# A change to a kernel

A Trainium2 kernel in raw Bass. Each change is traced through the code before it is run; then its result is given, and at the end why.

## The inputs

From the reference program:

~~~python
D_MODEL = 1024
BATCH = 1
SEQ = 1024
DEPTH = 1
DEC_BATCH = 8
DEC_SEQ = 8
PAST_LEN = 1024
PAGE_SIZE = 128
SB_HEADS = 8
SB_HEAD_DIM = 64
SB_WIDTH = SB_HEADS * SB_HEAD_DIM
Q_BLOCK = 128
SB_BIAS_INIT = -6.0
SSM_INNER = D_MODEL
SSM_HEAD_DIM = 64
SSM_HEADS = SSM_INNER // SSM_HEAD_DIM
SSM_GROUPS = 2
SSM_STATE = 128
CONV_WIDTH = 4
SSM_CHUNK = 128
CONV_DIM = SSM_INNER + 2 * SSM_GROUPS * SSM_STATE
PEER_HEADS = 8
PEER_KEYS = 128
PEER_EXPERTS = PEER_KEYS * PEER_KEYS
PEER_KEY_DIM = 256
PEER_TOPK = 16
PEER_TOKEN_BLOCK = 128
EPS = 1e-6
IN_SPLIT_SIZES = (SB_WIDTH, SB_WIDTH, SB_WIDTH, SSM_INNER, CONV_DIM, SSM_HEADS, D_MODEL, D_MODEL)
IN_PROJ_COLS = 3 * SB_WIDTH + SSM_INNER + CONV_DIM + SSM_HEADS + 2 * D_MODEL
kernel_name = 'hybrid_stickbreak_ssd_peer_decode_step'
~~~

The reference program's inputs, by name, type and shape:

~~~text
x_prompt: float32 [1, 1024, 1024]
x_sample: float32 [8, 8, 1024]
cache_k: float32 [1, 80, 128, 8, 64]
cache_v: float32 [1, 80, 128, 8, 64]
state_conv: float32 [1, 8, 3, 1536]
state_ssm: float32 [1, 8, 16, 64, 128]
page_table: int32 [8, 8]
c_prompt: float32 [1, 1024]
c_sample: float32 [8, 1024]
norm1_w: float32 [1, 1024]
norm2_w: float32 [1, 1024]
w_ada: float32 [1, 1024, 6144]
b_ada: float32 [1, 6144]
w_in: float32 [1, 1024, 6160]
sb_bias: float32 [1, 8]
conv_w: float32 [1, 4, 1536]
conv_b: float32 [1, 1536]
dt_bias: float32 [1, 16]
a_log: float32 [1, 16]
d_skip: float32 [1, 16]
ssm_norm_w: float32 [1, 1024]
w_br_attn: float32 [1, 512, 1024]
w_br_ssm: float32 [1, 1024, 1024]
w_out: float32 [1, 1024, 1024]
peer_w_query: float32 [1, 1024, 2048]
peer_keys1: float32 [1, 128, 128]
peer_keys2: float32 [1, 128, 128]
peer_u: float32 [1, 16384, 1024]
peer_v: float32 [1, 16384, 1024]
norm_f_w: float32 [1024]
~~~

## The kernel

This version passes the check below. Parts that the changes do not touch are left out, as marked.

~~~python
from contextlib import ExitStack, contextmanager
import numpy as np
import concourse.bass as bass
from concourse import mybir
ALU = mybir.AluOpType
ACT = mybir.ActivationFunctionType
AX = mybir.AxisListType
F32 = mybir.dt.float32
F16 = mybir.dt.float16
I32 = mybir.dt.int32
U32 = mybir.dt.uint32
P = 128
D = 1024
KC = D // P
SEQ = 1024
NSEQ = 8
LS = 8
TS = NSEQ * LS
T = SEQ + TS
# ... lines 20 to 23 left out
SH, SP_ = 16, 64
NG, NST = 2, 128
# ... lines 26 to 32 left out
TILES = SEQ // P
# ... lines 34 to 50 left out
CH_Q, CH_K, CH_Z, CH_X, CH_G = 0, 4, 8, 16, 28
NCH = 44
RING = 4
MOD_FIRST = 2 * KC
NMOD = 6 * KC
C_ONE, C_NEG, C_NTRI, C_TRI, C_STRICT, C_ID, C_IOTA, C_BTRI, C_BSTRICT, C_SEQ, C_PAIR, C_TOK, C_SIDE = (
    0, 128, 256, 384, 512, 640, 768, 896, 960, 1024, 1032, 1096, 1098)
NCONST = 1100
W_N1, W_N2, W_NF, W_SSM, W_DSKIP, W_BADA, W_SB, W_CB, W_CW, W_DTB, W_AL = (
    0, 8, 16, 24, 32, 40, 88, 96, 108, 156, 172)
NPAR = 188
class Chain:
    def __init__(self, eng, sem, passed=None):
        self.eng, self.sem, self.passed, self.base, self.n = eng, sem, passed, 0, 0
    def mark(self, ins):
        self.n += 1
        ins.then_inc(self.sem, 1)
        return self.base + self.n
    def wait(self, count):
        self.eng.wait_ge(self.sem, count)
    def link(self, ins):
        self.wait(self.mark(ins))
# ... lines 73 to 76 left out
    def turns(self, i, count, per):
        start = self.base + self.n
        self.base, self.n = i * per + start, 0
        yield
        assert self.n == per, (self.n, per)
        self.base, self.n = start + count * per, 0
# ... lines 83 to 103 left out
def build(nc, a):
    with ExitStack() as top:
        taken = []
        def sem(name):
            taken.append(nc.alloc_semaphore(name=name))
            return taken[-1]
        def keep(name, shape, dt=F32):
            return top.enter_context(nc.sbuf_tensor(name, shape, dt))
        s = dict(
            const=keep("const", [P, NCONST]),
            par=keep("par", [P, NPAR]),
            mod=keep("mod", [P, 48, 1 + NSEQ]),
            h_top=keep("h_top", [P, 1]),
            cond_act=keep("cond_act", [P, KC, 1 + NSEQ]),
            h=keep("h", [P, KC, T]),
            rstd=keep("rstd", [P, T]),
            gain=keep("gain", [P, KC, 1 + NSEQ]),
# ... lines 121 to 129 stand in the diff
                nc.clear_and_free_semaphores(taken)
                taken.clear()
                nc.all_engine_barrier()
# ... lines 133 to 139 stand in the diff
        a["g"] = nc.dram_tensor("tmp_g", (NK, P, TD), F32, kind="Internal").ap()
        a["g_rows"] = nc.dram_tensor("tmp_g_rows", (NK, P, ROW_W), F32, kind="Internal").ap()
        s["row_v"], s["row_g"] = keep("row_v", [P, NROWS], U32), keep("row_g", [P, NROWS], U32)
        s["row_gate"] = keep("row_gate", [P, NROWS])
        with nc.sbuf_tensor("h_parts", [P, 2, KC, T], F16) as s["h16"], \
                nc.sbuf_tensor("u_chunks", [P, 4, KC, P], F32) as s["u"], \
                nc.sbuf_tensor("u_parts", [P, 2, 4, KC, P], F16) as s["u16"]:
# ... lines 147 to 153 left out
class Norm:
    def __init__(self, nc, sem, name, src, squares, s, psum, chunks=KC, rstd=None):
        self.nc, self.src, self.sq, self.s, self.psum, self.chunks = nc, src, squares, s, psum, chunks
# ... lines 157 to 162 left out
    def squares(self, act, loaded=None):
# ... lines 164 to 194 left out
def modulated(dve, link, s, src, dst, norm_w, shift, scale, scaled):
# ... lines 196 to 205 left out
    own = dst[:, :, SEQ:T].rearrange("p k (s l) -> p k s l", l=LS)
# ... lines 207 to 215 left out
    def __init__(self, nc, ctx, sem, name, a, s, first, count, ring, spare, step=STEP, also=()):
        self.a, self.s, self.first, self.count, self.ring = a, s, first, count, ring
        self.step, self.also = step, also
        fresh = ring - len(spare)
        own = ctx.enter_context(nc.sbuf_tensor(name + "_sweep", [P, fresh, KC * P], F32)) if fresh else None
# ... lines 221 to 239 left out
        self.s, self.ps = s, psum
# ... lines 241 to 246 left out
        self.found, self.turned, self.powered, self.spread, self.ready = (
            sem("tops_found"), sem("tops_turned"), sem("powered"), sem("scales_spread"), sem("scales_ready"))
# ... lines 249 to 252 left out
    def spread_out(self, pe, c):
        pe.wait_ge(self.powered, c + 1)
        pe.matmul(self.ps[:, P:P + 2 * self.N], self.s["const"][0:self.ROWS, C_ONE:C_ONE + P],
                  self.diag[:, :, :], start=True, stop=True).then_inc(self.spread, 1)
# ... lines 257 to 264 left out
        ident = self.s["const"][0:self.ROWS, C_ID:C_ID + self.N].unsqueeze(1)
# ... lines 266 to 274 left out
        mm = pe.matmul(bank, left(x), right(y), start=first and x == 0 and y == 0, stop=last and x == 1)
# ... lines 276 to 292 left out
        ring = ctx.enter_context(nc.sbuf_tensor("ada_ring", [P, MOD_FIRST, KC, P], F32))
        cond = ctx.enter_context(nc.sbuf_tensor("cond", [P, KC, N], F32))
        rows = ctx.enter_context(nc.sbuf_tensor("mod_rows", [N, MOD_FIRST, P], F32))
        cond_act = s["cond_act"]
        mod_ps = ctx.enter_context(nc.psum_tensor("mod_ps", [N, GROUPS, 512], F32))
# ... lines 298 to 301 left out
        ada_in = [sem(f"ada_in{g}") for g in range(GROUPS)]
        cond_ready = sem("cond_ready")
        mod_summed, rows_ready, mod_turned = sem("mod_summed"), sem("mod_rows_ready"), sem("mod_turned")
# ... lines 305 to 365 left out
        def sb(name, shape):
            return ctx.enter_context(nc.sbuf_tensor(name, shape, F32))
        ring = sb("in_ring", [P, RING, KC, P])
# ... lines 369 to 379 left out
        state = sb("state", [P, 12, NSEQ, CW - 1])
        tail = sb("tail", [P, 12, 1 + NSEQ, CW - 1])
        ps = ctx.enter_context(nc.psum_tensor("in_ps", [P, 2 * NS, 512], F32))
# ... lines 383 to 403 left out
        sweep = Sweep(nc, ctx, sem, "proj", a, s, 0, SWEPT, 2, [s["rstd"][:, 0:KC * P]])
# ... lines 405 to 644 left out
                    dve.tensor_tensor(s["dt_tok"][0:n, t, :], ps_dt[0:n, 0:SH],
                                      s["par"][0:n, W_DTB:W_DTB + SH], ALU.add).then_inc(dt_taken, 1)
# ... lines 647 to 649 left out
def attend_phase(nc, a, s, sem):
    with ExitStack() as ctx:
        def sb(name, shape):
            return ctx.enter_context(nc.sbuf_tensor(name, shape, F32))
# ... lines 654 to 677 left out
        z_rows = sb("z_rows", [P, NPAGE * PAGE])
# ... lines 679 to 711 left out
        const = s["const"]
# ... lines 713 to 730 left out
        with nc.Block() as block:
# ... lines 732 to 741 left out
                def load(h, u):
                    row = h * HD if isinstance(h, int) else bass.ds(h * HD, HD)
                    rows = slice(row, row + HD) if isinstance(h, int) else row
                    sp.dma_start(q[:, u, :], q_rows[rows, 0:SEQ]).then_inc(qk_in[u], 16)
                    sp.dma_start(k[:, u, :], k_rows[rows, 0:SEQ]).then_inc(qk_in[u], 16)
# ... lines 747 to 1015 left out
                    dve.tensor_copy(bias, s["par"][:, bass.ds(i * 2 + (u + W_SB), 1)] if not isinstance(i, int) else
                                    s["par"][:, i * 2 + u + W_SB:i * 2 + u + W_SB + 1]).then_inc(bias_in_v, 1)
# ... lines 1018 to 1072 left out
            def _(act):
# ... lines 1074 to 1100 left out
                def take_past(i):
# ... lines 1102 to 1104 left out
                    for g in range(2):
                        rows = slice(g * HD, (g + 1) * HD)
                        to = o_s[rows, at, :].rearrange("p o (x e l) -> p (o x) e l", e=2, l=LS)
                        ins = act.copy(to, src[rows, :, :, g * LS:(g + 1) * LS])
                    ins.then_inc(s_o_taken, 1)
                def sample(i, u, n):
                    first = isinstance(i, int) and u == 0
# ... lines 1112 to 1129 left out
                def head(i, u):
# ... lines 1131 to 1149 left out
                    def take(half, after):
                        act.wait_ge(pv_done, base + after)
                        rows = slice(half * HD, (half + 1) * HD)
                        act.copy(out[rows, u, :], os_[rows, :]).then_inc(o_taken, 1)
# ... lines 1154 to 1165 left out
                    for half in range(2):
                        cols = slice(half * HALF, (half + 1) * HALF)
                        act.dma_start(a["o"][bass.ds(at, HD) if not isinstance(i, int) else slice(at, at + HD), cols],
                                      out[half * HD:(half + 1) * HD, u, :]).then_inc(o_out[u], 16)
# ... lines 1170 to 1172 left out
def ssd_phase(nc, a, s, sem):
    with ExitStack() as ctx:
        def sb(name, shape):
            return ctx.enter_context(nc.sbuf_tensor(name, shape, F32))
        def ps(name, cols):
# ... lines 1178 to 1208 stand in the diff
        h0_in, st_out = [sem(f"h0_in{u}") for u in range(2)], [sem(f"st_out{u}") for u in range(2)]
        last_out = sem("last_out")
        own_b, s_free = sem("own_b"), sem("s_free")
        const, par = s["const"], s["par"]
        ident = const[:, C_ID:C_ID + P]
        h0 = sb("h0", [P, 2, D])
        bseq = sb("bseq", [P, 2, NG, NST])
# ... lines 1216 to 1222 stand in the diff
        mod_turned = sem("mod_rest_turned")
        h1 = sb("h1", [P, 2, D])
        def heads(t, g):
            return t[:, g * PER_G:(g + 1) * PER_G, :]
# ... lines 1227 to 1250 stand in the diff
                    if q >= 2:
# ... lines 1252 to 1259 left out
                    sp.wait_ge(st_out[u], 16 * (NSEQ // 2))
# ... lines 1261 to 1327 stand in the diff
                    pe.matmul(y_ps[rows:rows + SP_, c * P:c * P + n], xdt[0:n, h, :], seg[0:n, h, 0:n],
                              start=(c % 4 == 0), stop=True, skip_group_check=True)
                for q in range(NSEQ):
                    pe.wait_ge(h0_in[q % 2], 16 * (q // 2 + 1))
                    for h in range(SH):
                        rows, c = (h % 2) * SP_, h // 2
# ... lines 1334 to 1336 left out
                    if q == NSEQ - 1:
                        mm.then_inc(y_done, 1)
# ... lines 1339 to 1344 left out
                    mm.then_inc(st_done, 1)
            @block.scalar
            def _(act):
                act.wait_ge(dta_done, 1)
                for x in (s["dt_tok"][:, 0:TILES, :], s["dt_tok"][0:TS, TILES, :]):
                    act.activation(x, x, ACT.Exp)
                act.activation(neg_a[:, :], par[:, W_AL:W_AL + SH], ACT.Exp).then_inc(dt_act, 1)
                act.wait_ge(dt_act, 1)
# ... lines 1353 to 1371 stand in the diff
                link = Chain(dve, chain)
                dve.sem_inc(taken, 2)
                link.mark(dve.memset(st[:, :], 0.0))
                dve.tensor_copy(dta[:, 0:TILES, :], s["dt_tok"][:, 0:TILES, :])
                link.link(dve.tensor_copy(dta[0:TS, TILES, :], s["dt_tok"][0:TS, TILES, :]))
                dve.tensor_scalar(s["dt_tok"][:, 0:TILES, :], dta[:, 0:TILES, :], CLAMP, None, ALU.min)
                dve.tensor_scalar(s["dt_tok"][0:TS, TILES, :], dta[0:TS, TILES, :], CLAMP, None,
                                  ALU.min).then_inc(dta_done, 1)
                dve.wait_ge(dt_act, 2)
                for rows, t in ((P, slice(0, TILES)), (TS, slice(TILES, TILES + 1))):
                    dt = s["dt_tok"][0:rows, t, :]
                    link.link(dve.tensor_tensor(dt, dt, dta[0:rows, t, :], ALU.max))
                    w = neg_a[0:rows, :].unsqueeze(1).to_broadcast([rows, t.stop - t.start, SH])
                    link.link(dve.scalar_tensor_tensor(dta[0:rows, t, :], dt, -1.0, w, ALU.mult, ALU.mult))
# ... lines 1386 to 1483 stand in the diff
                    slot = q % 2
                    if q >= 2:
                        dve.wait_ge(st_done, TILES + q - 1)
# ... lines 1487 to 1490 left out
                    link.link(dve.tensor_tensor(
                        h1[:, slot, :].rearrange("p (h k) -> p h k", k=SP_),
                        h0[:, slot, :].rearrange("p (h k) -> p h k", k=SP_),
                        growth[:, :, q].unsqueeze(2).to_broadcast([P, SH, SP_]), ALU.mult))
# ... lines 1495 to 1501 stand in the diff
        n = ap.shape[-1]
        dve.scalar_tensor_tensor(dst[:, t0:t0 + n], ap, gate[:, 0:1], dst[:, t0:t0 + n], ALU.mult, ALU.add)
    own = dst[:, SEQ:T].rearrange("p (q l) -> p q l", l=LS)
# ... lines 1505 to 1507 left out
def merge_phase(nc, a, s, sem):
    with ExitStack() as ctx:
        def sb(name, shape):
            return ctx.enter_context(nc.sbuf_tensor(name, shape, F32))
# ... lines 1512 to 1518 left out
        ps = ctx.enter_context(nc.psum_tensor("merge_ps", [P, 2 * NS, 512], F32))
        o_in = sem("o_in")
        br_in = [sem(f"br_in{u}") for u in range(2)]
# ... lines 1522 to 1528 stand in the diff
        rstds = [s["rstd"], sb("rstd_group", [P, T])]
# ... lines 1530 to 1532 left out
        norm = Norm(nc, sem, "norm2", x, y, s, ps)
        EACH = 5
        sweep = Sweep(nc, ctx, sem, "merge", a, s, SWEPT, NK - SWEPT, EACH, [], 2 * EACH, range(2 * EH))
        with nc.Block() as block:
# ... lines 1537 to 1540 left out
            def _(sp):
                sp.dma_start(o[:, :, :], a["o"].rearrange("(c p) t -> p c t", p=P)).then_inc(o_in, 16)
                def branch(m, u):
                    sp.dma_start(wa[:, u, :, :], a["w_attn"][m]).then_inc(br_in[u], 16)
                    sp.dma_start(wb[:, u, :, :], a["w_ssm"][m]).then_inc(br_in[u], 16)
                    sp.dma_start(gates[:, u, 0, :], a["proj"][m + CH_G]).then_inc(br_in[u], 16)
# ... lines 1547 to 1552 stand in the diff
                        branch(i * 2 + u, u)
# ... lines 1554 to 1564 left out
            def _(pe):
# ... lines 1566 to 1568 left out
                with pe.Fori(0, KC // 2) as i:
                    for u in range(2):
                        pe.wait_ge(br_in[u], (i + 1) * 64)
                        for j, (t0, n) in enumerate(SPLITS):
                            pe.wait_ge(banks_taken, i * (2 * NS) + u * NS + j + 1)
# ... lines 1574 to 1604 left out
            def _(dve):
                link = Chain(dve, chain)
                dve.sem_inc(mix_taken, 2)
                for g in range(NG):
                    group[g].vector(dve)
                    if g == 0:
                        dve.sem_inc(banks_taken, NS)
                    for c in range(g * HALF_C, (g + 1) * HALF_C):
                        ins = dve.scalar_tensor_tensor(y[:, c, :], y[:, c, :],
# ... lines 1614 to 1616 left out
                with dve.Fori(0, KC // 2) as i:
                    for u in range(2):
                        dve.wait_ge(br_in[u], (i + 1) * 64)
                        for j, (t0, n) in enumerate(SPLITS):
# ... lines 1621 to 1624 left out
                            ins = dve.tensor_tensor(hm, ps[:, NS + j, 0:n], gates[:, u, 1, t0:t0 + n], ALU.mult)
                            ins.then_inc(banks_taken, 1)
                            dve.wait_ge(banks_taken, i * (2 * NS) + u * NS + j + 1 + NS)
# ... lines 1628 to 1633 stand in the diff
                        dve.wait_ge(mix_done, i * (2 * NS) + (u + 1) * NS)
                        gate = s["mod"][:, bass.ds(m + 2 * KC, 1), :].rearrange("p o q -> p (o q)")
                        xm = x[:, bass.ds(m, 1), :].rearrange("p o t -> p (o t)")
                        src = [(t0, ps[:, u * NS + j, 0:min(n, SEQ - t0)]) for j, (t0, n) in enumerate(SPLITS)]
# ... lines 1638 to 1644 left out
def query_phase(nc, a, s, sem):
    with ExitStack() as ctx:
        def sb(name, shape, dt=F32):
            return ctx.enter_context(nc.sbuf_tensor(name, shape, dt))
# ... lines 1649 to 1829 left out
    def chunk(self, per=1, off=0, to=1):
# ... lines 1831 to 1834 left out
        def sb(name, shape, dt=F32):
            return ctx.enter_context(nc.sbuf_tensor(name, shape, dt))
# ... lines 1837 to 1868 left out
        ps = ctx.enter_context(nc.psum_tensor("dot_ps", [P, NS, 512], F32))
# ... lines 1870 to 1883 left out
        const, units = s["const"], s["units"]
# ... lines 1885 to 1902 left out
        PART = DENSE - 1
# ... lines 1904 to 2225 left out
                def keep_rows(t, first, parts):
                    dve.wait_ge(picked, t + 1)
                    one, two = spot[:, 0, :], spot[:, 1, :]
                    link.link(dve.tensor_copy(spot[:, 0:2, :], pick[:, 0:2, :]))
                    link.mark(dve.tensor_scalar(spot[:, 2, :], two, 2, 9, ALU.logical_shift_right,
                                                ALU.logical_shift_left))
                    link.link(dve.tensor_scalar(spot[:, 3, :], one, 2, None, ALU.logical_shift_left))
                    link.link(dve.tensor_tensor(spot[:, 2, :], spot[:, 2, :], spot[:, 3, :], ALU.bitwise_or))
                    link.link(dve.tensor_scalar(spot[:, 3, :], two, 3, None, ALU.bitwise_and))
                    link.link(dve.tensor_tensor(spot[:, 2, :], spot[:, 2, :], spot[:, 3, :], ALU.bitwise_or))
                    link.link(dve.scalar_tensor_tensor(place_f[:, :], pick[:, 1, :], float(NK), pick[:, 0, :],
                                                       ALU.mult, ALU.add))
                    link.link(dve.tensor_scalar(place_f[:, :], place_f[:, :], float(ROW_W),
                                                const[:, C_TOK + first:C_TOK + first + 1], ALU.mult, ALU.add))
                    for p0, p1, c0, c1, to in parts:
                        for dst, src in ((s["row_v"], spot[:, 2, :]), (s["row_g"], place_f[:, :]),
                                         (s["row_gate"], pick[:, 2, :])):
                            ins = dve.tensor_copy(dst[p0:p1, to:to + c1 - c0], src[p0:p1, c0:c1])
                    link.link(ins)
# ... lines 2245 to 2295 left out
        def sb(name, shape, dt=F32):
            return ctx.enter_context(nc.sbuf_tensor(name, shape, dt))
# ... lines 2298 to 2310 left out
        ps = ctx.enter_context(nc.psum_tensor("totals_ps", [P, BANKS + HELD, 512], F32))
# ... lines 2312 to 2346 left out
        def rounds(eng, turn, first=0):
# ... lines 2348 to 2372 left out
                def load_x():
                    for k in range(KC):
                        if k == 0:
                            sp.wait_ge(v_split, LAST * GRP)
                        if k == 3:
                            sp.wait_ge(a_split, LAST * GRP)
                        if k == 6:
                            sp.wait_ge(row_added, 1 + NROWS)
                        sp.dma_start(x_of(k), a["x_mid"][:, k, :]).then_inc(x_in, 16)
# ... lines 2382 to 2582 left out
        squares = ctx.enter_context(nc.sbuf_tensor("squares_end", [P, KC, T], F32))
        ps = ctx.enter_context(nc.psum_tensor("end_ps", [P, NS, 512], F32))
# ... lines 2585 to 2603 left out
                    dve.scalar_tensor_tensor(x[:, k, :], x[:, k, :], s["par"][:, W_NF + k:W_NF + k + 1],
                                             s["rstd"][:, :], ALU.mult, ALU.mult).then_inc(y_ready, 1)
# ... lines 2606 to 2622 left out
    par = np.concatenate([
        channels(i["norm1_w"][0]), channels(i["norm2_w"][0]), channels(i["norm_f_w"]),
        channels(i["ssm_norm_w"][0]), channels(np.repeat(i["d_skip"][0], SP_)), channels(i["b_ada"][0]),
        wide(i["sb_bias"][0]), channels(i["conv_b"][0]),
        i["conv_w"][0].reshape(CW, 12, P).transpose(2, 1, 0).reshape(P, 12 * CW),
        wide(i["dt_bias"][0]), wide(i["a_log"][0]),
# ... lines 2629 to 2678 left out
~~~

## The check

Each version is built for the chip and then run in the instruction-level simulator with its race detector on. The run must end, and the outputs must be finite and agree with the reference within bounds. A version can fail by a data race, a semaphore race, a deadlock, NaN or inf, wrong values, a read of memory that it has not written, or a refusal by the build. The simulator fills memory that was never written with NaN and refuses most reads of bytes that still belong to an earlier tile.

## Change 1, to the kernel above

~~~diff
--- before.py
+++ after.py
@@ -121,9 +121,9 @@
             u_tops=keep("u_tops", [P, NK + 2 * EH]),
             units=keep("units", [P, 8]),
         )
-        with nc.sbuf_tensor("x", [P, KC, T], F32) as s["x"], \
-                nc.sbuf_tensor("dt_tok", [P, TILES + 1, SH], F32) as s["dt_tok"]:
-            with nc.sbuf_tensor("squares", [P, KC, T], F32) as s["y"]:
+        with nc.sbuf_tensor("dt_tok", [P, TILES + 1, SH], F32) as s["dt_tok"]:
+            with nc.sbuf_tensor("x", [P, KC, T], F32) as s["x"], \
+                    nc.sbuf_tensor("squares", [P, KC, T], F32) as s["y"]:
                 ada_phase(nc, a, s, sem)
             with nc.sbuf_tensor("v_tok", [P, TILES + 1, AW], F32) as s["v_tok"]:
                 project_phase(nc, a, s, sem)
@@ -133,7 +133,8 @@
                 attend_phase(nc, a, s, sem)
             with nc.sbuf_tensor("y", [P, KC, T], F32) as s["y"]:
                 ssd_phase(nc, a, s, sem)
-                merge_phase(nc, a, s, sem)
+                with nc.sbuf_tensor("x_again", [P, KC, T], F32) as s["x"]:
+                    merge_phase(nc, a, s, sem)
         nc.clear_and_free_semaphores(taken)
         nc.all_engine_barrier()
         a["sc"] = nc.dram_tensor("tmp_sc", (TILES + 1, P, 2 * EH, NK), F32, kind="Internal").ap()
@@ -1178,31 +1179,31 @@
             return ctx.enter_context(nc.psum_tensor(name, [P, cols], F32))
         NX = CONV // P
         PER_G = SH // NG
-        xc = sb("xc", [P, 2, NX, P])
+        xc = sb("xc", [P, 3, NX, P])
         zc = sb("zc", [P, 2, KC, P])
         st = sb("st", [P, D])
         dta = sb("dta", [P, TILES + 1, SH])
         neg_a = sb("neg_a", [P, SH])
-        dt_c = sb("dt_c", [P, SH])
-        dta_c = sb("dta_c", [P, SH])
         acs = sb("acs", [P, SH])
         acs_all = sb("acs_all", [P, TILES, SH])
-        xdt = sb("xdt", [P, SH, SP_])
-        xend = sb("xend", [P, SH, SP_])
-        btok = sb("btok", [P, NG, NST])
+        xdt_ = sb("xdt", [P, 2, SH, SP_])
+        xend_ = sb("xend", [P, 2, SH, SP_])
+        btok_ = sb("btok", [P, 2, NG, NST])
         cbm = sb("cbm", [P, NG, P])
-        seg = sb("seg", [P, SH, P])
-        grow = sb("grow", [P, SH, P])
+        seg_ = sb("seg", [P, 2, SH, P])
+        grow_ = sb("grow", [P, 2, SH, P])
         end = sb("end", [P, SH])
-        decay = sb("decay", [P, SH])
-        xt_ps = ps("xt_ps", 1024)
-        bc_ps, acs_ps, ab_ps = ps("bc_ps", 512), ps("acs_ps", 512), ps("ab_ps", 2048)
-        y_ps, st_ps = xt_ps, ab_ps
-        in_ = [sem(f"ssd_in{u}") for u in range(2)]
-        dta_done, dt_ready, head_done, spread = sem("dta_done"), sem("dt_ready"), sem("head_done"), sem("spread")
-        seg_ready, grown, seg_exp, tail_in, y_done, st_done, taken = (
-            sem("seg_ready"), sem("grown"), sem("seg_exp"), sem("tail_in"), sem("y_done"), sem("st_done"),
-            sem("ssd_taken"))
+        decay_ = sb("decay", [P, 2, SH])
+        xt_ps, y_ps, ab_ps = ps("xt_ps", 1024), ps("y_ps", 1024), ps("ab_ps", 1024)
+        bc_ps, acs_ps = ps("bc_ps", 512), ps("acs_ps", 512)
+        st_ps = xt_ps
+        PART = SH // 4
+        xc_in, zc_in = [sem(f"ssd_x_in{r}") for r in range(3)], [sem(f"ssd_z_in{r}") for r in range(2)]
+        dta_done, spread, xt_done, bc_done = sem("dta_done"), sem("spread"), sem("xt_done"), sem("bc_done")
+        xdt_ready, cbm_ready, seg_part, st_taken = (
+            sem("xdt_ready"), sem("cbm_ready"), sem("seg_part"), sem("state_taken"))
+        grown, seg_exp, tail_in, y_done, st_done, taken = (
+            sem("grown"), sem("seg_exp"), sem("tail_in"), sem("y_done"), sem("st_done"), sem("ssd_taken"))
         b_ready, acs_done, dta_ready = sem("b_ready"), sem("acs_done"), sem("dta_ready")
         dt_act = sem("dt_act")
         chain = sem("ssd_chain")
@@ -1216,7 +1217,7 @@
         growth = sb("growth", [P, SH, NSEQ])
         ring = sb("ada_rest", [P, RING, KC, P])
         HALF_RING = RING // 2
-        mod_ps = acs_ps[0:1 + NSEQ, HALF_RING * P:2 * HALF_RING * P]
+        mod_ps = acs_ps[0:1 + NSEQ, :]
         mod_rows = s["h"][0:1 + NSEQ, :, :].rearrange("q k t -> q (k t)")[:, 0:(NMOD - MOD_FIRST) * P].rearrange(
             "q (c m) -> q c m", m=P)
         ada_in, mod_summed, mod_kept = sem("ada_rest_in"), sem("mod_rest_summed"), sem("mod_rest_kept")
@@ -1227,24 +1228,29 @@
         with nc.Block() as block:
             @block.sync
             def _(sp):
-                def load(chunk, u):
-                    cols = bass.ds(chunk * P, P)
-                    x_rows = a["proj"][CH_X:CH_X + NX].rearrange("c p t -> p c t")
-                    z_rows = a["proj"][CH_Z:CH_Z + KC].rearrange("c p t -> p c t")
-                    sp.dma_start(xc[:, u, :, :], x_rows[:, :, cols]).then_inc(in_[u], 16)
-                    sp.dma_start(zc[:, u, :, :], z_rows[:, :, cols]).then_inc(in_[u], 16)
-                with sp.Fori(0, TILES // 2) as i:
-                    for u in range(2):
-                        sp.wait_ge(taken, i * 2 + u + 1)
-                        load(i * 2 + u, u)
-                        sp.wait_ge(mod_summed, (i * 2 + u) * 2 + 2)
-                        src = a["w_ada"][bass.ds(i * (2 * RING) + (u * RING + MOD_FIRST), RING)]
-                        sp.dma_start(ring[:, :, :, :], src.rearrange("c p k m -> p c k m")).then_inc(ada_in, 16)
-                sp.wait_ge(taken, TILES + 1)
-                sp.dma_start(xc[:, 0, :, 0:TS],
-                             a["proj"][CH_X:CH_X + NX].rearrange("c p t -> p c t")[:, :, SEQ:T]).then_inc(in_[0], 16)
-                sp.dma_start(zc[:, 0, :, 0:TS],
-                             a["proj"][CH_Z:CH_Z + KC].rearrange("c p t -> p c t")[:, :, SEQ:T]).then_inc(in_[0], 16)
+                x_rows = a["proj"][CH_X:CH_X + NX].rearrange("c p t -> p c t")
+                z_rows = a["proj"][CH_Z:CH_Z + KC].rearrange("c p t -> p c t")
+                def load_x(c):
+                    cols = slice(c * P, min(T, (c + 1) * P))
+                    if c >= 3:
+                        sp.wait_ge(taken, c)
+                    sp.dma_start(xc[:, c % 3, :, 0:cols.stop - cols.start], x_rows[:, :, cols]).then_inc(xc_in[c % 3], 16)
+                def load_z(c):
+                    cols = slice(c * P, min(T, (c + 1) * P))
+                    if c >= 2:
+                        sp.wait_ge(taken, c + 1)
+                    sp.dma_start(zc[:, c % 2, :, 0:cols.stop - cols.start], z_rows[:, :, cols]).then_inc(zc_in[c % 2], 16)
+                for c in range(2):
+                    load_x(c)
+                for c in range(TILES + 1):
+                    if c < TILES:
+                        sp.wait_ge(mod_summed, c + 1)
+                        at = c * RING + MOD_FIRST
+                        sp.dma_start(ring[:, :, :, :],
+                                     a["w_ada"][at:at + RING].rearrange("c p k m -> p c k m")).then_inc(ada_in, 16)
+                    if c + 2 <= TILES:
+                        load_x(c + 2)
+                    load_z(c)
                 sp.wait_ge(taken, TILES + 2)
                 sp.dma_start(a["ssm_out"][0], st[:, :]).then_inc(last_out, 16)
                 for q in range(NSEQ):
@@ -1261,67 +1267,103 @@
                 sp.wait_ge(last_out, 16)
             @block.tensor
             def _(pe):
-                def first(chunk, n, u, tri, loads):
-                    x = xc[:, u, :, 0:n]
-                    pe.wait_ge(in_[u], loads)
-                    pe.wait_ge(taken, chunk + 2)
-                    for c in range(KC):
-                        mm = pe.transpose(xt_ps[0:n, c * P:(c + 1) * P], x[:, c, :], ident)
-                    mm.then_inc(head_done, 1)
+                def tri(n):
+                    return const[0:n, C_TRI:C_TRI + n] if n == P else const[0:n, C_BTRI:C_BTRI + n]
+                def transposed(c, n):
+                    pe.wait_ge(xc_in[c % 3], 16 * (c // 3 + 1))
+                    if c >= 2:
+                        pe.wait_ge(st_taken, c - 1)
+                    for k in range(KC):
+                        mm = pe.transpose(xt_ps[0:n, k * P:(k + 1) * P], xc[:, c % 3, k, 0:n], ident)
+                    mm.then_inc(xt_done, 1)
+                def both(c, n):
+                    if c >= 1:
+                        pe.wait_ge(b_ready, c)
+                        pe.wait_ge(cbm_ready, c)
                     for g in range(NG):
-                        pe.transpose(bc_ps[0:n, g * NST:(g + 1) * NST], x[:, KC + g, :], ident)
-                        mm = pe.matmul(bc_ps[0:n, 256 + g * P:256 + g * P + n], x[:, KC + g, :],
-                                       x[:, KC + NG + g, :], start=True, stop=True)
-                    mm.then_inc(head_done, 1)
-                    pe.wait_ge(dt_ready, chunk + 1)
-                    if n < P:
-                        pe.matmul(acs_ps[0:n, 0:SH], tri[0:n, 0:n], dta_c[0:n, :], start=True,
-                                  stop=True).then_inc(acs_done, 1)
-                    for h in range(SH):
-                        mm = pe.matmul(ab_ps[:, h * P:h * P + n], dta_c[0:n, h:h + 1].to_broadcast([n, P]),
-                                       tri[0:n, 0:n], start=True, stop=True)
-                        if h % 4 == 3:
-                            mm.then_inc(spread, 1)
-                def part_of_mod(chunk, half):
-                    pe.wait_ge(mod_kept, chunk * 2 + half + 1)
+                        b, ct = xc[:, c % 3, KC + g, 0:n], xc[:, c % 3, KC + NG + g, 0:n]
+                        pe.transpose(bc_ps[0:n, g * NST:(g + 1) * NST], b, ident)
+                        mm = pe.matmul(bc_ps[0:n, 256 + g * P:256 + g * P + n], b, ct, start=True, stop=True)
+                    mm.then_inc(bc_done, 1)
+                def spread_out(c, n, k):
+                    turn = c * 4 + k
+                    if turn >= 2:
+                        pe.wait_ge(grown, turn - 1)
+                        pe.wait_ge(seg_part, turn - 1)
+                    for m in range(PART):
+                        h = k * PART + m
+                        to = (k % 2) * 512 + m * P
+                        mm = pe.matmul(ab_ps[:, to:to + n], dta[0:n, c, h:h + 1].to_broadcast([n, P]), tri(n),
+                                       start=True, stop=True)
+                    mm.then_inc(spread, 1)
+                def results(c, heads_):
+                    if heads_[0] == 0:
+                        pe.wait_ge(tail_in, c + 1)
+                        pe.wait_ge(taken, c + 2)
+                        if c >= 1:
+                            pe.wait_ge(st_taken, c)
+                    r = c % 2
+                    for h in heads_:
+                        rows, k = (h % 2) * SP_, h // 2
+                        out = y_ps[rows:rows + SP_, k * P:(k + 1) * P]
+                        pe.matmul(out, xdt_[:, r, h, :], seg_[:, r, h, :], start=True, stop=False)
+                        mm = pe.matmul(out, st[:, h * SP_:(h + 1) * SP_], grow_[:, r, h, :], start=False, stop=True)
+                    if heads_[-1] == SH - 1:
+                        mm.then_inc(y_done, 1)
+                def state(c):
+                    if c + 1 < TILES:
+                        pe.wait_ge(xdt_ready, c + 2)
+                    for g in range(NG):
+                        mm = pe.matmul(st_ps[:, g * 512:(g + 1) * 512], btok_[:, c % 2, g, :],
+                                       heads(xend_[:, c % 2], g), start=True, stop=True)
+                    mm.then_inc(st_done, 1)
+                def part_of_mod(c, half):
+                    if half == 0:
+                        pe.wait_ge(ada_in, c * 16 + 16)
+                        pe.wait_ge(mod_kept, c + 1)
+                    own = slice(half * HALF_RING, (half + 1) * HALF_RING)
                     for k in range(KC):
-                        mm = pe.matmul(mod_ps, s["cond_act"][:, k, :],
-                                       ring[:, half * HALF_RING:(half + 1) * HALF_RING, k, :],
+                        mm = pe.matmul(mod_ps[:, own.start * P:own.stop * P], s["cond_act"][:, k, :], ring[:, own, k, :],
                                        start=(k == 0), stop=(k == KC - 1), skip_group_check=True)
-                    mm.then_inc(mod_summed, 1)
-                pe.sem_inc(mod_summed, 2)
+                    if half == 1:
+                        mm.then_inc(mod_summed, 1)
+                pe.sem_inc(mod_summed, 1)
                 pe.wait_ge(dta_ready, 1)
                 pe.matmul(acs_ps[:, 0:TILES * SH], const[:, C_TRI:C_TRI + P], dta[:, 0:TILES, :], start=True,
                           stop=True).then_inc(acs_done, 1)
-                with pe.Fori(0, TILES // 2) as i:
-                    for u in range(2):
-                        chunk = i * 2 + u
-                        first(chunk, P, u, const[:, C_TRI:C_TRI + P], (i + 1) * 32)
-                        pe.wait_ge(ada_in, chunk * 16 + 16)
-                        pe.wait_ge(seg_ready, chunk + 1)
-                        part_of_mod(chunk, 0)
-                        pe.wait_ge(tail_in, chunk + 1)
-                        for h in range(SH):
-                            rows, c = (h % 2) * SP_, h // 2
-                            out = y_ps[rows:rows + SP_, c * P:(c + 1) * P]
-                            pe.matmul(out, xdt[:, h, :], seg[:, h, :], start=True, stop=False)
-                            mm = pe.matmul(out, st[:, h * SP_:(h + 1) * SP_], grow[:, h, :], start=False, stop=True)
-                        mm.then_inc(y_done, 1)
-                        for g in range(NG):
-                            mm = pe.matmul(st_ps[:, g * 512:(g + 1) * 512], btok[:, g, :], heads(xend, g),
-                                           start=True, stop=True)
-                        mm.then_inc(st_done, 1)
-                        part_of_mod(chunk, 1)
-                n = TS
-                pe.wait_ge(mod_kept, TILES * 2 + 1)
+                transposed(0, P)
+                both(0, P)
+                for k in range(4):
+                    spread_out(0, P, k)
+                for c in range(TILES):
+                    if c + 1 < TILES:
+                        transposed(c + 1, P)
+                        both(c + 1, P)
+                        spread_out(c + 1, P, 0)
+                        spread_out(c + 1, P, 1)
+                    results(c, range(0, SH // 2))
+                    if c + 1 < TILES:
+                        spread_out(c + 1, P, 2)
+                        spread_out(c + 1, P, 3)
+                    results(c, range(SH // 2, SH))
+                    state(c)
+                    part_of_mod(c, 0)
+                    part_of_mod(c, 1)
+                pe.wait_ge(mod_kept, TILES + 1)
                 turned = y_ps[:, 0:(NMOD - MOD_FIRST) * (1 + NSEQ)].rearrange("p (c q) -> p c q", q=1 + NSEQ)
                 pe.wait_ge(taken, TILES + 2)
                 for c in range(NMOD - MOD_FIRST):
                     mm = pe.transpose(turned[:, c, :], mod_rows[:, c, :],
                                       const[0:1 + NSEQ, C_ID:C_ID + 1 + NSEQ])
                 mm.then_inc(mod_turned, 1)
-                pe.wait_ge(mod_kept, TILES * 2 + 2)
-                first(TILES, n, 0, const[:, C_BTRI:C_BTRI + TS], TILES // 2 * 32 + 32)
+                pe.wait_ge(mod_kept, TILES + 2)
+                n = TS
+                transposed(TILES, n)
+                both(TILES, n)
+                pe.matmul(acs_ps[0:n, 0:SH], tri(n), dta[0:n, TILES, :], start=True, stop=True).then_inc(acs_done, 1)
+                for k in range(4):
+                    spread_out(TILES, n, k)
+                xdt, seg, grow, xend, btok = (x[:, 0] for x in (xdt_, seg_, grow_, xend_, btok_))
                 pe.wait_ge(tail_in, TILES + 1)
                 for h in range(SH):
                     rows, c = (h % 2) * SP_, h // 2
@@ -1353,19 +1395,22 @@
                 act.activation(s["dt_tok"][:, 0:TILES, :], s["dt_tok"][:, 0:TILES, :], ACT.Ln, bias=1.0)
                 act.activation(s["dt_tok"][0:TS, TILES, :], s["dt_tok"][0:TS, TILES, :], ACT.Ln,
                                bias=1.0).then_inc(dt_act, 1)
-                def middle(chunk, n):
-                    act.wait_ge(head_done, chunk * 2 + 2)
-                    act.copy(btok[0:n, :, :],
+                def middle(c, n):
+                    r = c % 2
+                    act.wait_ge(bc_done, c + 1)
+                    if c >= 2:
+                        act.wait_ge(st_done, c - 1)
+                    act.copy(btok_[0:n, r, :, :],
                              bc_ps[0:n, 0:256].rearrange("p (g k) -> p g k", g=NG)).then_inc(b_ready, 1)
-                    for b in range(4):
-                        act.wait_ge(spread, chunk * 4 + b + 1)
-                        src = ab_ps[:, b * 512:(b + 1) * 512].rearrange("p (h i) -> p h i", i=P)
-                        act.activation(grow[:, b * 4:(b + 1) * 4, 0:n], src[:, :, 0:n], ACT.Exp).then_inc(grown, 1)
-                    act.wait_ge(seg_ready, chunk + 1)
-                    act.activation(seg[0:n, :, 0:n], seg[0:n, :, 0:n], ACT.Exp).then_inc(seg_exp, 1)
-                with act.Fori(0, TILES // 2) as i:
-                    for u in range(2):
-                        middle(i * 2 + u, P)
+                    for k in range(4):
+                        act.wait_ge(spread, c * 4 + k + 1)
+                        src = ab_ps[:, (k % 2) * 512:(k % 2 + 1) * 512].rearrange("p (h i) -> p h i", i=P)
+                        act.activation(grow_[:, r, k * PART:(k + 1) * PART, 0:n], src[:, :, 0:n],
+                                       ACT.Exp).then_inc(grown, 1)
+                    act.wait_ge(seg_part, c * 4 + 4)
+                    act.activation(seg_[0:n, r, :, 0:n], seg_[0:n, r, :, 0:n], ACT.Exp).then_inc(seg_exp, 1)
+                for c in range(TILES):
+                    middle(c, P)
                 middle(TILES, TS)
             @block.vector
             def _(dve):
@@ -1386,98 +1431,106 @@
                 dve.sem_inc(dta_ready, 1)
                 dve.wait_ge(acs_done, 1)
                 link.link(dve.tensor_copy(acs_all[:, :, :].rearrange("p c h -> p (c h)"), acs_ps[:, 0:TILES * SH]))
-                def start(chunk, n, u, tri):
-                    at = bass.ds(chunk, 1) if not isinstance(chunk, int) else slice(chunk, chunk + 1)
-                    dve.tensor_copy(dt_c[0:n, :], s["dt_tok"][0:n, at, :].rearrange("p o h -> p (o h)"))
-                    dve.tensor_copy(dta_c[0:n, :],
-                                    dta[0:n, at, :].rearrange("p o h -> p (o h)")).then_inc(dt_ready, 1)
-                    dve.wait_ge(dt_ready, chunk + 1)
-                    dve.wait_ge(head_done, chunk * 2 + 1)
+                def start(c, n):
+                    r = c % 2
+                    tri = const[0:n, C_TRI:C_TRI + n] if n == P else const[0:n, C_BTRI:C_BTRI + n]
+                    dve.wait_ge(xt_done, c + 1)
                     for g in range(NG):
-                        link.mark(dve.tensor_tensor(
-                            heads(xdt, g)[0:n],
+                        ins = dve.tensor_tensor(
+                            heads(xdt_[:, r], g)[0:n],
                             xt_ps[0:n, g * 512:(g + 1) * 512].rearrange("p (h k) -> p h k", k=SP_),
-                            dt_c[0:n, g * PER_G:(g + 1) * PER_G].unsqueeze(2).to_broadcast([n, PER_G, SP_]),
-                            ALU.mult))
-                    dve.wait_ge(b_ready, chunk + 1)
+                            s["dt_tok"][0:n, c, g * PER_G:(g + 1) * PER_G].unsqueeze(2).to_broadcast([n, PER_G, SP_]),
+                            ALU.mult)
+                    ins.then_inc(xdt_ready, 1)
+                    dve.wait_ge(bc_done, c + 1)
                     cb = bc_ps[0:n, 256:512].rearrange("p (g i) -> p g i", g=NG)[:, :, 0:n]
-                    link.mark(dve.tensor_tensor(cbm[0:n, :, 0:n], cb,
-                                                tri[0:n, 0:n].unsqueeze(1).to_broadcast([n, NG, n]), ALU.mult))
+                    dve.tensor_tensor(cbm[0:n, :, 0:n], cb, tri.unsqueeze(1).to_broadcast([n, NG, n]),
+                                      ALU.mult).then_inc(cbm_ready, 1)
                     if n < P:
                         dve.wait_ge(acs_done, 2)
                         link.link(dve.tensor_copy(acs[0:n, :], acs_ps[0:n, 0:SH]))
-                    else:
-                        link.link(dve.tensor_copy(acs[:, :], acs_all[:, at, :].rearrange("p o h -> p (o h)")))
-                    for h in range(SH):
-                        if h % 4 == 0:
-                            dve.wait_ge(grown, chunk * 4 + h // 4 + 1)
-                        ins = dve.tensor_scalar(seg[0:n, h, 0:n], ab_ps[0:n, h * P:h * P + n], acs[0:n, h:h + 1],
-                                                0.0, ALU.subtract, ALU.min)
-                    ins.then_inc(seg_ready, 1)
-                def scale(chunk, n, u):
+                    for k in range(4):
+                        dve.wait_ge(spread, c * 4 + k + 1)
+                        for m in range(PART):
+                            h, at = k * PART + m, (k % 2) * 512 + m * P
+                            lead = acs[0:n, h:h + 1] if n < P else acs_all[:, c, h:h + 1]
+                            ins = dve.tensor_scalar(seg_[0:n, r, h, 0:n], ab_ps[0:n, at:at + n], lead, 0.0,
+                                                    ALU.subtract, ALU.min)
+                        ins.then_inc(seg_part, 1)
+                def scale(c, n):
+                    r = c % 2
+                    grow = grow_[:, r]
+                    dve.wait_ge(grown, c * 4 + 4)
                     if n == P:
-                        link.link(dve.tensor_copy(decay[:, :], grow[:, :, P - 1]))
+                        link.link(dve.tensor_copy(decay_[:, r, :], grow[:, :, P - 1]))
                     else:
                         own = grow[:, :, 0:n].rearrange("p h (q l) -> p h q l", l=LS)[:, :, :, LS - 1]
                         link.link(dve.tensor_copy(growth[:, :, :], own))
                     for g in range(NG):
-                        ct = xc[:, u, KC + NG + g, 0:n].unsqueeze(1).to_broadcast([P, PER_G, n])
+                        ct = xc[:, c % 3, KC + NG + g, 0:n].unsqueeze(1).to_broadcast([P, PER_G, n])
                         x = heads(grow, g)[:, :, 0:n]
-                        link.mark(dve.tensor_tensor(x, x, ct, ALU.mult))
-                    dve.wait_ge(seg_exp, chunk + 1)
-                def kernel_(n):
+                        dve.tensor_tensor(x, x, ct, ALU.mult)
+                    dve.wait_ge(seg_exp, c + 1)
+                def kernel_(c, n):
+                    dve.wait_ge(cbm_ready, c + 1)
                     for g in range(NG):
-                        x = heads(seg, g)[0:n, :, 0:n]
-                        link.mark(dve.tensor_tensor(
-                            x, x, cbm[0:n, g, 0:n].unsqueeze(1).to_broadcast([n, PER_G, n]), ALU.mult))
-                def close(chunk, t, n, u):
+                        x = heads(seg_[:, c % 2], g)[0:n, :, 0:n]
+                        dve.tensor_tensor(x, x, cbm[0:n, g, 0:n].unsqueeze(1).to_broadcast([n, PER_G, n]), ALU.mult)
+                def close(c, t, n):
+                    dve.wait_ge(zc_in[c % 2], 16 * (c // 2 + 1))
                     y = s["y"][:, :, t]
-                    for c in range(KC):
-                        ins = dve.scalar_tensor_tensor(y[:, c, :], xc[:, u, c, 0:n],
-                                                       par[:, W_DSKIP + c:W_DSKIP + c + 1],
-                                                       y_ps[:, c * P:c * P + n], ALU.mult, ALU.add)
+                    for k in range(KC):
+                        ins = dve.scalar_tensor_tensor(y[:, k, :], xc[:, c % 3, k, 0:n],
+                                                       par[:, W_DSKIP + k:W_DSKIP + k + 1],
+                                                       y_ps[:, k * P:k * P + n], ALU.mult, ALU.add)
                     link.link(ins)
-                    dve.tensor_tensor(y, y, zc[:, u, :, 0:n], ALU.mult).then_inc(taken, 1)
-                def keep_rows(chunk, half):
-                    dve.wait_ge(mod_summed, chunk * 2 + half + 3)
-                    dve.tensor_copy(mod_rows[:, bass.ds(chunk * RING + half * HALF_RING, HALF_RING), :],
+                    dve.tensor_tensor(y, y, zc[:, c % 2, :, 0:n], ALU.mult).then_inc(taken, 1)
+                def keep_rows(c):
+                    dve.wait_ge(mod_summed, c + 2)
+                    dve.tensor_copy(mod_rows[:, c * RING:(c + 1) * RING, :],
                                     mod_ps.rearrange("q (c m) -> q c m", m=P)).then_inc(mod_kept, 1)
+                def prepare(c):
+                    r = c % 2
+                    start(c, P)
+                    scale(c, P)
+                    link.link(dve.tensor_copy(end[:, :], seg_[:, r, :, P - 1]))
+                    kernel_(c, P)
+                    dve.wait_ge(xdt_ready, c + 1)
+                    dve.tensor_tensor(xend_[:, r, :, :], xdt_[:, r, :, :],
+                                      end[:, :].unsqueeze(2).to_broadcast([P, SH, SP_]),
+                                      ALU.mult).then_inc(tail_in, 1)
+                def finish(c):
+                    dve.wait_ge(y_done, c + 1)
+                    st3 = st[:, :].rearrange("p (h k) -> p h k", k=SP_)
+                    link.link(dve.tensor_tensor(st3, st3, decay_[:, c % 2, :].unsqueeze(2).to_broadcast([P, SH, SP_]),
+                                                ALU.mult))
+                    dve.wait_ge(st_done, c + 1)
+                    dve.tensor_tensor(st[:, :], st[:, :], st_ps[:, :], ALU.add).then_inc(st_taken, 1)
+                    close(c, slice(c * P, (c + 1) * P), P)
+                    keep_rows(c)
                 dve.sem_inc(mod_kept, 1)
-                with dve.Fori(0, TILES // 2) as i, link.turns(i, TILES // 2, 2 * 14):
-                    for u in range(2):
-                        chunk = i * 2 + u
-                        start(chunk, P, u, const[:, C_TRI:C_TRI + P])
-                        scale(chunk, P, u)
-                        keep_rows(chunk, 0)
-                        link.link(dve.tensor_copy(end[:, :], seg[:, :, P - 1]))
-                        kernel_(P)
-                        dve.tensor_tensor(xend[:, :, :], xdt[:, :, :],
-                                          end[:, :].unsqueeze(2).to_broadcast([P, SH, SP_]),
-                                          ALU.mult).then_inc(tail_in, 1)
-                        dve.wait_ge(st_done, chunk + 1)
-                        st3 = st[:, :].rearrange("p (h k) -> p h k", k=SP_)
-                        link.link(dve.tensor_tensor(st3, st3,
-                                                    decay[:, :].unsqueeze(2).to_broadcast([P, SH, SP_]), ALU.mult))
-                        dve.wait_ge(y_done, chunk + 1)
-                        ins = dve.tensor_tensor(st[:, 0:512], st[:, 0:512], st_ps[:, 0:512], ALU.add)
-                        link.mark(ins)
-                        link.mark(dve.tensor_tensor(st[:, 512:], st[:, 512:], st_ps[:, 512:1024], ALU.add))
-                        keep_rows(chunk, 1)
-                        close(chunk, bass.ds(chunk * P, P), P, u)
+                prepare(0)
+                for c in range(TILES):
+                    if c >= 1:
+                        finish(c - 1)
+                    if c + 1 < TILES:
+                        prepare(c + 1)
+                finish(TILES - 1)
+                xdt, seg, grow, xend, btok = (x[:, 0] for x in (xdt_, seg_, grow_, xend_, btok_))
                 n = TS
                 dve.wait_ge(mod_turned, 1)
                 offset = s["par"][:, W_BADA + MOD_FIRST:W_BADA + NMOD].unsqueeze(2)
                 dve.tensor_tensor(s["mod"][:, MOD_FIRST:NMOD, :],
                                   y_ps[:, 0:(NMOD - MOD_FIRST) * (1 + NSEQ)].rearrange("p (c q) -> p c q", q=1 + NSEQ),
                                   offset.to_broadcast([P, NMOD - MOD_FIRST, 1 + NSEQ]), ALU.add).then_inc(mod_kept, 1)
-                start(TILES, n, 0, const[:, C_BTRI:C_BTRI + TS])
-                scale(TILES, n, 0)
+                start(TILES, n)
+                scale(TILES, n)
                 last = seg[0:n, :, 0:n].rearrange("p h (q l) -> p h q l", l=LS)[:, :, :, LS - 1]
                 pick = h1[0:n, 0, 0:SH * NSEQ].rearrange("p (h q) -> p h q", q=NSEQ)
                 mask = const[0:n, C_SEQ:C_SEQ + NSEQ]
                 link.link(dve.tensor_tensor(pick, last, mask.unsqueeze(1).to_broadcast([n, SH, NSEQ]), ALU.mult))
                 link.link(dve.tensor_reduce(end[0:n, :], pick, AX.X, ALU.add))
-                kernel_(n)
+                kernel_(TILES, n)
                 dve.tensor_tensor(xend[0:n, :, :], xdt[0:n, :, :],
                                   end[0:n, :].unsqueeze(2).to_broadcast([n, SH, SP_]), ALU.mult).then_inc(tail_in, 1)
                 for q in range(NSEQ):
@@ -1495,7 +1548,7 @@
                     dve.wait_ge(st_done, TILES + q + 1)
                     dve.tensor_tensor(h1[:, slot, :], h1[:, slot, :], st_ps[:, 0:1024], ALU.add).then_inc(s_free, 1)
                 dve.wait_ge(y_done, TILES + 1)
-                close(TILES, slice(SEQ, T), n, 0)
+                close(TILES, slice(SEQ, T), n)
                 dve.wait_ge(taken, TILES + 3)
 def add_gated(dve, link, dst, gate, src, src_sample, spare):
     for t0, ap in src:
@@ -1522,7 +1575,7 @@
         out_in = [sem(f"out_in{u}") for u in range(2)]
         y_ready, br_done, br_taken, parted = sem("y_ready"), sem("br_done"), sem("br_taken"), sem("parted")
         mix_done, mix_taken, x_out, h_scaled = sem("mix_done"), sem("mix_taken"), sem("x_out"), sem("h2_scaled")
-        banks_taken = sem("banks_taken")
+        banks_taken, x_back = sem("banks_taken"), sem("x_back")
         chain = sem("merge_chain")
         y, h, x = s["y"], s["h"], s["x"]
         HALF_C = KC // NG
@@ -1547,6 +1600,7 @@
                     sp.dma_start(gates[:, u, 1, :], a["proj"][m + (CH_G + KC)]).then_inc(br_in[u], 16)
                 for u in range(2):
                     branch(u, u)
+                sp.dma_start(x[:, :, :], a["x"]).then_inc(x_back, 16)
                 with sp.Fori(1, KC // 2) as i:
                     for u in range(2):
                         sp.wait_ge(br_taken, (i - 1) * (2 * NS) + (u + 1) * NS)
@@ -1628,6 +1682,7 @@
                             dve.tensor_tensor(hm, hm, part[:, j, 0:n], ALU.add).then_inc(br_taken, 1)
                         for k in range(EACH):
                             sweep.vector(dve, i, EACH * u + k)
+                dve.wait_ge(x_back, 16)
                 with dve.Fori(0, KC // 2) as i, link.turns(i, KC // 2, 2):
                     for u in range(2):
                         m = i * 2 + u
~~~

### Trace

1. Hunks in order.
   - Allocation: `x` lives only through `ada_phase`. `x_again` wraps `merge_phase`.
   - ssd buffers: `xc` has three slots. `xdt_`, `xend_`, `btok_`, `seg_`, `grow_`, `decay_` have two. `dt_c` and `dta_c` are gone. `y_ps` is separate, `ab_ps` is halved, and `st_ps = xt_ps`.
   - `mod_ps` becomes all 512 columns of `acs_ps`, nine rows.
   - sync: unrolled loads under `xc_in`, `zc_in`, `taken`, `mod_summed`.
   - tensor: the next chunk's `transposed`, `both`, `spread_out` are issued around `results`, `state`, `part_of_mod`.
   - scalar: `middle` waits on `bc_done`, `spread`, `seg_part`.
   - vector: `start`, `scale`, `prepare`, `finish`, then the tail with slot 0 names.
   - merge: `x` reloaded from `a["x"]` under `x_back`.

2. Space. PSUM: xt 2 banks, y 2, ab 2, bc 1, acs 1, total 8; before it was 2+1+1+4 = 8. SBUF in ssd, per partition: xc +6144, xdt +4096, xend +4096, btok +1024, seg +8192, grow +8192, decay +64, minus 128, giving +31680. `x` returns 8*1088*4 = 34816. The phase is 3136 bytes smaller. Merge holds `y` and `x_again` at the same sizes as before.

3. Is `x` valid in merge? `sp.dma_start(x[:, :, :], a["x"]).then_inc(x_back, 16)` writes it all, and the mixing loop on the vector engine starts after `dve.wait_ge(x_back, 16)`. The lines by which `ada_phase` loads it, and any use of `s["x"]` in the projection, are left out, so layout equality cannot be read here. Norm2's squares come from the mixed x, which follows that wait.

4. Sync queue. Trip 0: `mod_summed` ≥ 1 is met by `pe.sem_inc(mod_summed, 1)`; ring, x(2) and z(0) are issued. Trip 1: needs `mod_summed` 2 after `part_of_mod(0)`; x(3) into slot 0 needs `taken` 3, which is 2 plus `close(0)`. That close needs z(0), already issued. Trip 6: x(8) into slot 2 needs `taken` 8, `close(5)`. Trip 8: z(8) into slot 0 needs 9, `close(6)`. Slot reuse is covered, since each close follows all readers of its chunk. The counts `16 * (c // 3 + 1)` and `16 * (c // 2 + 1)` match.

5. Can tensor and vector block each other? c=0: `transposed(1)`, `both(1)` (b_ready 1, cbm_ready 1), spread turns 4 and 5 (grown and seg_part 3 and 4), all produced by chunk 0. `results(0)` needs tail_in 1 and taken 2. Turn 6 needs seg_part 5, from `prepare(1)`, which follows `prepare(0)`. `state(0)` needs xdt_ready 2, also `prepare(1)`. c=4: `transposed(5)` needs st_taken 4, `finish(3)`; that needs y_done 4, st_done 4, mod_summed 5, all from tensor trip 3. `part_of_mod(4)` needs mod_kept 5, again `finish(3)`. c=7: no next chunk; `finish(7)` gives st_taken 8, taken 10, mod_kept 9. Tail: `turned` waits 9 and 10, then mod_kept 10 comes from the bias add. No cycle.

6. Is xt_ps overwritten too early? `transposed(1)` follows spread turn 3, whose `seg_part` wait follows the vector reads for chunk 0. `state(c)` waits `xdt_ready, c + 2`, and `transposed(c + 1)` waits until `finish(c-1)` has added the state. Before the tail, `taken` 10 covers st_taken 8. The transfer of `st_ps` to these banks holds.

7. Double-buffered slots. Vector writes of seg, xdt and xend for c+2 come after `finish(c)`, with y_done c+1 and st_done c+1. Scalar writes of grow for c+2 follow spread turns queued behind `results(c)`; matmuls complete in program order by the Trainium skill's TensorE page. `btok_` is guarded by `act.wait_ge(st_done, c - 1)`. Chunk 8 uses r = 0, which agrees with `x[:, 0]`.

8. `mod_ps` now covers the acs columns. The first write waits mod_kept 1, which the vector queue posts after the linked copy to `acs_all`. Half 1's start clears bits but not half 0's finished data. One `mod_summed` after half 1 and one `keep_rows` agree.

9. Same-engine dependencies on vector: xdt is awaited through `xdt_ready`, cbm through `cbm_ready`, end and decay through `link.link`. The `st` add of `finish(6)` is followed by the linked instruction in `close` before `finish(7)` reads `st`. These close.

10. Now the removed waits. Previously the vector engine had `dve.wait_ge(grown, chunk * 4 + h // 4 + 1)` before reading each ab bank, so the scalar read of that bank had ended. Now it has only `dve.wait_ge(spread, c * 4 + k + 1)`. The scalar engine has the same `act.wait_ge(spread, c * 4 + k + 1)` and reads `ab_ps[:, (k % 2) * 512:...]`. For c=0, k=0 both are released by spread = 1: scalar runs Exp over bank 0 of ab while vector runs `tensor_scalar` from `ab_ps[0:n, at:at + n]` in that same bank, on all four quadrants. Does another semaphore order them? `grown` is waited by vector only in `scale`, after all four parts. `seg_part` is waited by scalar only after its four reads. Tensor waits on both, but that protects only the next overwrite. The pair is unordered.

11. The bc bank repeats it. `dve.wait_ge(b_ready, chunk + 1)` was removed before the cb read. Scalar copies columns 0:256 and vector reads 256:512, both after `bc_done`. Disjoint columns do not help: the Trainium skill's PSUM page says ScalarE and VectorE accesses to one bank and quadrant collide, reads against reads included, with wrong data and an error. So both sides being reads does not close it.

12. Overlap in time on ab is likely: for each k, both engines wake at the same increment when idle. Scalar's Exp takes 512 elements per partition, and vector takes four reads of 128. A detector limited to conflicts with a write would miss this; how the check treats two reads is not printed.

13. Weighing. Slot counts, space, the semaphore cycle and the state handover close. The fault found is the unordered scalar and vector access to the bc bank and then to the ab banks, first reachable in chunk 0. The forecast is a PSUM bank conflict reported as a data race. The remaining doubt is whether read against read is flagged, and the unseen layout of `a["x"]`.

Verdict before the run: it fails with a data race (chance of passing: 42 in 100).

### Result

The version failed with a data race.

~~~text
PsumBankConflict: PSUM bank conflict (core 0): Activation READ(bc_ps) and the earlier DVE READ(bc_ps) both use PSUM bank 6, partitions 0-31, and nothing orders them: the earlier instruction is DVE instruction #915 and engine Activation is only synchronized with DVE instructions through #911.
Prior Instruction I-10844 : DVE TensorTensor wait:S[bc_done]>=1 out=[dt.float32@cbm_set:[[256, 128], [1, 256]]] in=[dt.float32@bc_ps_set+256:[[512, 128], [1, 256]], dt.float32@const_set+384:[[1100, 128], [0, 2], [1, 128]]] op=AluOpType.mult  update:S[cbm_ready]++1
Current Instruction I-10703 : ACT TensorCopy wait:S[bc_done]>=1 out=[dt.float32@btok_set:[[512, 128], [1, 256]]] in=[dt.float32@bc_ps_set:[[512, 128], [1, 256]]]  update:S[b_ready]++1
~~~

## Trying a fix

Step 11 names this fault: for chunk 0, Activation's I-10703 and DVE's I-10844 both read bank 6 (bc_ps) after bc_done>=1, and Activation is ordered only through DVE #911, not #915. Step 10's ab_ps pair has the same slip. Vector must follow b_ready and each grown.

~~~diff
--- before.py
+++ after.py
@@ -1443,5 +1443,5 @@
                             ALU.mult)
                     ins.then_inc(xdt_ready, 1)
-                    dve.wait_ge(bc_done, c + 1)
+                    dve.wait_ge(b_ready, c + 1)
                     cb = bc_ps[0:n, 256:512].rearrange("p (g i) -> p g i", g=NG)[:, :, 0:n]
                     dve.tensor_tensor(cbm[0:n, :, 0:n], cb, tri.unsqueeze(1).to_broadcast([n, NG, n]),
@@ -1451,5 +1451,5 @@
                         link.link(dve.tensor_copy(acs[0:n, :], acs_ps[0:n, 0:SH]))
                     for k in range(4):
-                        dve.wait_ge(spread, c * 4 + k + 1)
+                        dve.wait_ge(grown, c * 4 + k + 1)
                         for m in range(PART):
                             h, at = k * PART + m, (k % 2) * 512 + m * P
~~~

`b_ready` and `grown` follow the scalar reads, which themselves follow `bc_done` and `spread`, so both pairs become ordered. Tensor still awaits both readers before overwriting. Scalar reaches all four reads without a new `seg_part`, and `prepare(c)` follows `finish(c - 2)`, which covers its `st_done` wait, so no cycle appears. No buffer grows. The left-out tail lines and the layout of `a["x"]` remain the main risk of a hidden second fault. Chance of passing: 84 in 100.

The patched version failed with a data race.

~~~text
RaceCondition: Single-core race (core 0)
WRITE(cbm) without proper synchronization with prior op READ(cbm) which is DVE instruction #936, but this WRITE is only synchronized with DVE instructions through #935.
Prior Instruction I-10874 : DVE TensorTensor wait:S[cbm_ready]>=1 out=[dt.float32@seg_set:[[4096, 128], [1, 1024]]] in=[dt.float32@seg_set:[[4096, 128], [1, 1024]], dt.float32@cbm_set:[[256, 128], [0, 8], [1, 128]]] op=AluOpType.mult 
Current Instruction I-10882 : DVE TensorTensor wait:S[b_ready]>=2 out=[dt.float32@cbm_set:[[256, 128], [1, 256]]] in=[dt.float32@bc_ps_set+256:[[512, 128], [1, 256]], dt.float32@const_set+384:[[1100, 128], [0, 2], [1, 128]]] op=AluOpType.mult  update:S[cbm_ready]++1
~~~

### A second try, on top of the first

The PSUM conflict is gone; a second fault that it hid now shows. I-10874 is the g = 0 multiply of `kernel_(0)` and reads `cbm`. I-10882 is the cb multiply of `start(1)` and overwrites `cbm`, which has one slot. Change 1 dropped the `link.mark` calls and issues `prepare(1)` straight after `prepare(0)`, with no `finish` between. `xdt_ready` and `cbm_ready` come from earlier DVE instructions. `b_ready` 2 follows `both(1)`, which waits only for `cbm_ready` 1. None follows the multiply, so the engine is synchronized through #935, not #936. A repair must await the multiplies before the next `cbm` write. Linking the last one in `kernel_` covers both groups and the tail's call. `end` is covered already, since the linked `decay_` copy precedes its next write.

~~~diff
--- before.py
+++ after.py
@@ -1476,5 +1476,7 @@
                     for g in range(NG):
                         x = heads(seg_[:, c % 2], g)[0:n, :, 0:n]
-                        dve.tensor_tensor(x, x, cbm[0:n, g, 0:n].unsqueeze(1).to_broadcast([n, PER_G, n]), ALU.mult)
+                        ins = dve.tensor_tensor(x, x, cbm[0:n, g, 0:n].unsqueeze(1).to_broadcast([n, PER_G, n]),
+                                                ALU.mult)
+                    link.link(ins)
                 def close(c, t, n):
                     dve.wait_ge(zc_in[c % 2], 16 * (c // 2 + 1))
~~~

The linked wait counts the g = 1 multiply and thereby everything earlier on the vector queue, so `start(c + 1)` overwrites `cbm` after its readers. The wait depends on the vector engine alone and cannot close a cycle. The chunk loop no longer uses `link.turns`, so no per-turn count has to match. In the chunk loop the other reused vector buffers have a link, `y_done` or `st_done` between uses. Left-out tail and merge lines remain the risk. Chance of passing: 84 in 100.

The patched version passed the check.

The run confirms that both cures pass together, though not on a chip. The scalar and vector reads of one bank no longer overlap. The link is needed only between `prepare(0)` and `prepare(1)`: later the link in `finish` stands between, so it is extra there and in the tail. "Scalar reaches all four reads without a new `seg_part`" is false: turns `c * 4 + 2` and `c * 4 + 3` await that chunk's parts. Still no cycle forms. `both(1)` waits not only for `cbm_ready` 1 but also for `b_ready` 1; that too comes before the multiply, so the finding stands.

## Why change 1 failed

The deciding rule is on the Trainium skill's PSUM page: two engines on one bank and quadrant collide, reads against reads included. The page reports wrong read data and an error on trn2, so a chip is likely harmed when the reads overlap. Before the change, `dve.wait_ge(b_ready, chunk + 1)` and the per-bank `grown` wait held VectorE back.

The second fault has its own rule: the check wants a VectorE write over bytes that an earlier VectorE instruction reads to follow a wait or an explicit drain that covers that read. Before the change, the linked decay multiply of `st`, and the link in `close`, stood between one chunk's `cbm` reads and the next chunk's write. The link answers the check; on a chip it may change no value, since VectorE's queue is strict FIFO and three other vector instructions stand between the last `cbm` read of chunk 0 and the next write.

The trace in hindsight. Step 11 decided the first failure, and step 10's ab conflict is of the same kind; no run reached it, and the patched version lacks it because of the `grown` waits. The first result settles step 12's doubt: two reads are flagged. Step 9 looked only at reads after writes. It did not ask whether `prepare(c + 1)` may overwrite `cbm` after the reads of chunk c, and the second run showed that it may not where no `finish` stands between. `end` is different: the linked `decay_` copy already covers its reuse. The recounted figures hold: 31680 and 3136 bytes, 8 PSUM banks, the `taken` and `mod_kept` values. Step 3's doubt about `a["x"]` is removed by the last run, since the merge hunks are unchanged and the outputs agreed with the reference.

To carry over. When a rewrite swaps a wait on another engine's finished PSUM read for a wait on the tensor engine's write, check whether anything still orders the two readers of one bank and quadrant; disjoint columns and read-only access do not make that safe. When it also moves the next chunk's preparation forward, check each reused slot of a buffer for a wait between its last read and its next write, on the same engine too.
